# A change to a kernel

A Trainium2 kernel in Tile. Each change is traced through the code before it is run; then its result is given, and at the end why.

## The inputs

From the reference program:

~~~python
D_MODEL = 1024
BATCH = 1
SEQ = 256
DEPTH = 2
PLE_DIM = 256
DIFF_HEADS = 8
DIFF_HEAD_DIM = 64
DIFF_V_DIM = 2 * DIFF_HEAD_DIM
MLA_HEADS = 8
MLA_Q_RANK = 384
MLA_KV_RANK = 256
MLA_NOPE_DIM = 64
MLA_ROPE_DIM = 32
MLA_V_DIM = 64
ROPE_THETA = 10000.0
REL_BUCKETS = 32
REL_MAX_DIST = 128
DENSE_FF = 2816
N_EXPERTS = 8
TOP_K = 2
EXPERT_FF = 3584
EXPERT_BLOCK = 128
Q_BLOCK = 128
EPS = 1e-5
DEEPNORM_ALPHA = (2.0 * DEPTH) ** 0.25
DEEPNORM_BETA = (8.0 * DEPTH) ** -0.25
N_DENSE = (DEPTH + 1) // 2
N_MOE = DEPTH // 2
DIFF_Q_COLS = DIFF_HEADS * 2 * DIFF_HEAD_DIM
DIFF_K_COLS = DIFF_HEADS * 2 * DIFF_HEAD_DIM
DIFF_V_COLS = DIFF_HEADS * DIFF_V_DIM
GATE_COLS = 2 * D_MODEL
IN_SIZES = (DIFF_Q_COLS, DIFF_K_COLS, DIFF_V_COLS, MLA_Q_RANK, MLA_KV_RANK, MLA_ROPE_DIM, GATE_COLS)
IN_SPLIT_IDX = [sum(IN_SIZES[:j + 1]) for j in range(len(IN_SIZES) - 1)]
IN_COLS = sum(IN_SIZES)
D_FF = 2816
A_CHUNK = 128
A_GROUPS = 4
A_GROUP_DIM = 128
B_WINDOW = 128
C_HEADS = 4
def setup_inputs(seed=0):
    out = dict(first_inputs(seed))
    for name, value in second_inputs(seed + 1).items():
        if name != "x":
            out[name + "_2"] = value
    return out
def setup_inputs(seed=0):
    import zlib
    import numpy as np
    out = dict(_drawn_inputs(seed))
    spreads = {}
    factors = {'mla_kv_norm_g': 3.198, 'attn_sinks_2': 3.117, 'b_gate': 4.577}
    for name, (base, spread) in spreads.items():
        noise = np.random.default_rng([zlib.crc32(name.encode()), seed]).standard_normal(out[name].shape)
        drawn = base * np.exp(spread * noise) if base else spread * noise
        out[name] = __import__('jax').numpy.asarray(drawn.astype(out[name].dtype))
    for name, factor in factors.items():
        out[name] = (out[name] * factor).astype(out[name].dtype)
    return out
~~~

## The kernel

This version passes the check below. Parts that the changes do not touch are left out, as marked.

~~~python
import math
from contextlib import ExitStack, contextmanager
import numpy as np
import concourse.bacc as bacc
import concourse.bass as bass
import concourse.tile as tile
from concourse import mybir
from concourse.bass_utils import run_bass_kernel_spmd
F32 = mybir.dt.float32
F32R = mybir.dt.float32r
BF16 = mybir.dt.bfloat16
I32 = mybir.dt.int32
# ... lines 13 to 15 left out
P = 128
D = 1024
# ... lines 18 to 21 left out
LEAD = 2
SLOTS = 23
KV_BUFS = 4
STAGES = 8
TOA = 3
TOB = 3
EV_PRIO = 100
DA_EVERY = (2, 2)
# ... lines 30 to 38 stand in the diff
LEAD_START = 5
# ... lines 40 to 46 stand in the diff
DONE = "done"
def host_constants():
    c = {}
    i = np.arange(P)
    ident = np.eye(P, dtype=np.float32)
    causal = np.where(i[None, :] <= i[:, None], 0.0, NEG).astype(np.float32)
    cmask = np.concatenate([np.zeros((P, P), np.float32), causal], 1)
    upper = (i[:, None] < i[None, :]).astype(np.float32)
    iota = np.broadcast_to(i.astype(np.float32), (P, P))
    e = np.arange(8)
    tie = np.broadcast_to((e[None, :] < e[:, None]).astype(np.float32).reshape(1, 64), (P, 64))
    thr = [-1.0e9] + [float(n) for n in range(1, 17)]
    thr += [float(math.ceil(16.0 * 8.0 ** (j / 16.0))) for j in range(1, 16)]
# ... lines 60 to 65 left out
    c["c1"] = np.ascontiguousarray(
        np.concatenate([ident, cmask, upper, iota, tril, tie, thr, blk, inv], 1), dtype=np.float32)
# ... lines 68 to 71 left out
    for h in range(8):
        s = np.float32(2.0 ** -(h + 1))
        alibi.append(np.where(valid, -s * dist, NEG))
    c["alibi"] = np.ascontiguousarray(np.stack(alibi, 1), dtype=np.float32)
    dec = []
    for off in (0, P):
        rows = []
        for h in range(4):
# ... lines 80 to 82 left out
            rows.append(m * P ** -0.5)
        dec.append(np.stack(rows, 1))
# ... lines 85 to 88 left out
for _n, _w in (("ident", 128), ("cmask", 256), ("upper", 128), ("iota", 128), ("tril", 128), ("tie", 64),
# ... lines 90 to 95 left out
GAIN_AT = {}
# ... lines 97 to 119 left out
def weight_plan():
    out = []
    def add(key, name, idx, c0, c1):
        out.append((key, name, idx, c0, c1))
    def chunks(n):
        return [(c, min(c + 512, n)) for c in range(0, n, 512)]
    def full(key, name, idx, n):
        for ci, (a, b) in enumerate(chunks(n)):
            add((key, ci), name, idx, a, b)
    for i in range(2):
        for ci in range(6):
            add((i, "qkv", ci), "w_in", (i,), ci * 512, ci * 512 + 512)
        for ci in range(2):
# ... lines 133 to 142 left out
        for ci in range(2):
            add((i, "pp", ci), "w_ple_proj", (i,), ci * 512, ci * 512 + 512)
        for ci in range(2):
            add((i, "pg", ci), "w_ple_gate", (i,), ci * 512, ci * 512 + 512)
        if i == 0:
            for ci, (a, b) in enumerate(chunks(2816)):
# ... lines 149 to 153 left out
    for l in range(2):
        def ffn(tag, wi, wo):
            for ci, (a, b) in enumerate(chunks(2816)):
# ... lines 157 to 164 left out
        for bi, br in enumerate(("a", "b", "c")):
# ... lines 166 to 174 left out
def weight_groups(shapes):
    out = []
    end = {}
    for key, name, idx, c0, c1 in weight_plan():
        if key is None:
            out.append(None)
# ... lines 181 to 185 left out
        for k in range(0, kc, step):
            lk = min(step, kc - k)
            at = end.get(name, 0)
            g.append((at, k, lk))
            end[name] = at + P * lk * n
        out.append((key, name, idx, c0, n, kc, g))
# ... lines 192 to 197 left out
        for at, k, lk in groups:
# ... lines 199 to 209 left out
def chunk_loads(name, n, kc, groups):
    out = []
    per = part_rows(n)
    for at, k, rows in groups:
        units = [(kk, min(per, rows - kk), k + kk, n, kc, kk + per >= rows) for kk in range(0, rows, per)]
        out.append(((name, at, rows, n), units))
    return out
class Stream:
# ... lines 218 to 226 left out
        self.held = {False: 0, True: 0}
        self.pin = True
        self.raw = {}
        self.ready = {}
    def unit(self, key, li, kk, sk, k0, n, kc, last):
        self.index.setdefault(key, []).append(len(self.splits))
        self.splits.append((li, kk, sk, k0, n, kc, last))
    def add(self, key, name, n, kc, groups):
        assert key not in self.index
        for load, units in chunk_loads(name, n, kc, groups):
            self.loads.append((load, None))
            for u in units:
                self.unit(key, len(self.loads) - 1, *u)
    def add_experts(self):
        self.experts_from = len(self.splits)
        for r in ORDER:
            for u in range(UNITS):
                ci = min(u // 4, 7)
                self.loads.append((u, r))
                self.unit((r, ci), len(self.loads) - 1, None, 2, 2 * (u - 4 * ci), 512, 8 if ci < 7 else 28, True)
    def split_pool(self, li):
        return self.loads[li][1] is not None and self.loads[li][0] % 2 == 1
    def load(self, parts=1):
# ... lines 250 to 254 left out
        if self.held[w] == (SPLIT_BUFS if w else RAW_BUFS) or rank is not None and rank not in self.m.expert:
# ... lines 256 to 263 left out
            r = self.m.praw.tile([P, 2048], F32, name="raw", tag="raw")
        if rank is None:
            name, at, rows, n = what
            r = r[:, :rows * n].rearrange("p (k n) -> p k n", k=rows)
            src = self.m.I[name][at:at + P * rows * n].rearrange("(p k n) -> p k n", p=P, k=rows)
            q = rows // parts
            for j in range(0, rows, q):
# ... lines 271 to 274 left out
        self.raw[li] = r
# ... lines 276 to 279 left out
    def ahead(self, j, n):
        while n and j + 1 < len(self.splits):
            j += 1
            n -= self.splits[j][1] is not None
        return j
    def need(self, idx):
        m = self.m
        nc = m.nc
        while self.next_split <= min(idx, len(self.splits) - 1):
            j = self.next_split
            li, kk, sk, k0, n, kc, last = self.splits[j]
            if kk is None:
# ... lines 292 to 314 left out
class Thread:
    def __init__(self, m):
        self.m = m
        self.later = []
    def defer(self, fn, after=2):
        self.later.append([after, fn])
# ... lines 321 to 325 left out
    def flush(self):
        while self.later:
            self.later.pop(0)[1]()
# ... lines 329 to 331 left out
        ps = m.pmm.tile([P, 512], F32, name="mm", tag="mm")
# ... lines 333 to 348 left out
    def gemm_slots(self, key, x64, x32=None):
        m = self.m
        ps = m.pmm.tile([P, 512], F32, name="mm", tag="mm")
        ps2 = m.aux(name="mm32") if x32 is not None else None
        for s in m.stream.index[key]:
            yield s
            li, _, sk, k0, n, kc, _ = m.stream.splits[s]
# ... lines 356 to 374 left out
class Model:
    def __init__(self, tc, I, out, stop=None):
        self.tc = tc
        self.nc = tc.nc
        self.I = I
# ... lines 380 to 404 left out
    def side(self, gen, every):
        h = [gen, every, 0]
        self.sides.append(h)
        return h
# ... lines 409 to 423 left out
    def drain(self, h):
        while h[0] is not None:
            self.side_step()
    def run_pair(self, g0, g1):
        S = self.stream
        def nxt(g):
# ... lines 430 to 473 left out
    def A(self, shape, dtype=F32, name="a"):
        return self.pa.tile(shape, dtype, name=name, tag="A")
    def st(self, shape, dtype=F32, name="st"):
        return self.pst.tile(shape, dtype, name=name, tag="st")
    def kvt(self, shape, dtype=F32, name="kv"):
        return self.pkv.tile(shape, dtype, name=name, tag="kv")
    def sm(self, n, dtype=F32, name="sm"):
        return self.psm.tile([P, n], dtype, name=name, tag="sm")
# ... lines 482 to 487 left out
    def rsqrt(self, v, n, eps, pre=None):
        nc = self.nc
        a = self.sm(n, name="rsv")
        nc.vector.tensor_scalar(out=a, in0=v, scalar1=eps, scalar2=None, op0=OP.add)
        g = self.sm(n, I32, name="rsg")
        nc.vector.tensor_scalar(out=g, in0=a.bitcast(I32), scalar1=-0.5, scalar2=float(0x5F1FFFF9), op0=OP.mult,
                                op1=OP.add)
        y = g.bitcast(F32)
        for c1, c0 in ((-0.703952253, 0.703952253 * 2.38924456), (-0.50000012, 1.50000036)):
            t = self.sm(n, name="rst")
            if n == 1:
                nc.vector.scalar_tensor_tensor(out=t, in0=y, scalar=a[:, 0:1], in1=y, op0=OP.mult, op1=OP.mult)
            else:
                nc.vector.tensor_tensor(out=t, in0=y, in1=y, op=OP.mult)
                nc.vector.tensor_tensor(out=t, in0=t, in1=a, op=OP.mult)
            nc.vector.tensor_scalar(out=t, in0=t, scalar1=c1, scalar2=c0, op0=OP.mult, op1=OP.add)
            z = self.sm(n, name="rsy")
            nc.vector.tensor_tensor(out=z, in0=y, in1=t, op=OP.mult)
            y = z
        return y
    def meansq(self, st, n=1):
        nc = self.nc
        mv = self.sm(2, name="mv")
# ... lines 511 to 515 left out
    def T(self, src, k0, nk, gain=None, scale=None, dst=None):
        nc = self.nc
        tp = self.aux((P, 4, P), name="tp")
# ... lines 519 to 540 left out
    def Tplain(self, src, cols, width, dst, on_act, pin=False):
        nc = self.nc
        tp = self.aux((P, 4, P), name="tp")
        for j, c in enumerate(cols):
            i = nc.tensor.transpose(tp[:width, j, :], c, self.ident)
            if pin:
                self.tc.keep_in_program_order(i)
        n = len(cols)
        if on_act:
            nc.scalar.copy(dst, tp[:width, :n, :])
        else:
            nc.vector.tensor_copy(dst, tp[:width, :n, :])
# ... lines 553 to 569 left out
        nc, I = self.nc, self.I
        c1 = self.pc.tile([P, C1_W], F32, name="c1")
        self.c1 = c1
        self.ident = c1[:, :P]
# ... lines 574 to 595 left out
    def setup_side(self):
        nc, I = self.nc, self.I
# ... lines 598 to 603 left out
        self.iota = cc("iota")
        self.tril = cc("tril")
        self.tie = cc("tie")
        for _ in range(SETUP_WAIT):
# ... lines 608 to 614 left out
        rw = sf("router").rearrange("p (k e) -> p k e", k=8)
# ... lines 616 to 624 left out
        for i in range(2):
            r0, _ = GAIN_AT["diff_subln_g"]
# ... lines 627 to 662 left out
        for part in (p1, p2, p3):
# ... lines 664 to 687 left out
        self.part = {2: (self.upper[:, 64:65], self.tril[:, 64:65], self.tril[:, 64:65])}
# ... lines 689 to 693 left out
        self.part[4] = (pm[:, 0:1], pm[:, 1:2], pm[:, 2:3])
# ... lines 695 to 744 left out
    def softmax_rows(self, s_ps, bias, rows, mx, sums, keys, init=None):
# ... lines 746 to 756 left out
    def diff_attention(self, t, i, qT, kTs, vs, o):
        nc = self.nc
        nk = t + 1
        G = 4 // nk
        n = 8 // G
        keys = nk * P
        st = [{} for _ in range(n)]
# ... lines 764 to 773 left out
        def soft(g):
# ... lines 775 to 778 left out
            rows = [(d["s"][m][:, hh, :], self.bias[t](g * G + hh), d["a"][m][:, hh, :], m * G + hh)
# ... lines 780 to 798 left out
                    nc.tensor.transpose(d["tp"][:, hh * nk + kb, :], d["a"][0][:, hh, kb * P:(kb + 1) * P], self.ident)
# ... lines 800 to 825 left out
        rs = self.rsqrt(m2, 8, 1e-5)
# ... lines 827 to 831 left out
    def plain_attention(self, t, score_mm, bias, v_of, oT, nh, banks, init=None, sink=None):
# ... lines 833 to 835 left out
        G = per * banks
        n = nh // G
        keys = nk * P
        st = [{} for _ in range(n)]
# ... lines 840 to 846 left out
        def soft(g):
# ... lines 848 to 851 left out
            rows = []
# ... lines 853 to 880 left out
                        nc.tensor.transpose(d["tp"][b][:, j * nk + kb, :], d["a"][b][:, j, kb * P:(kb + 1) * P],
                                            self.ident)
# ... lines 883 to 908 left out
    def layernorm(self, z, st, g, b, stats=None):
        nc = self.nc
        x = self.A([P, D], F32, name="xln")
        def centre(c, w):
            s = slice(c * 256, (c + w) * 256)
            nc.vector.scalar_tensor_tensor(out=x[:, s], in0=z[:, s], scalar=mv[:, 0:1], in1=g[:, s], op0=OP.subtract,
                                           op1=OP.mult)
        if stats is not None:
            mv, rs = stats
            centre(0, 2)
        else:
            mv = self.sm(2, name="mv")
            nc.vector.bn_aggr(mv, st)
            centre(0, 2)
            rs = self.rsqrt(mv[:, 1:2], 1, 1e-5)
        def piece(c):
            if c == 2:
                centre(2, 2)
            s = slice(c * 256, c * 256 + 256)
            nc.vector.scalar_tensor_tensor(out=x[:, s], in0=x[:, s], scalar=rs[:, 0:1], in1=b[:, s], op0=OP.mult,
                                           op1=OP.add)
        return x, piece
    def ln_T(self, th, x, piece, gain=None):
        xg = [self.A([P, 2, 4, P], F32R, name="tg"), None]
        with self.tc.high_priority(offset=EV_PRIO):
# ... lines 934 to 961 left out
    def thread1(self, t):
        nc, I = self.nc, self.I
        th = Thread(self)
# ... lines 965 to 971 left out
        for i in range(2):
# ... lines 973 to 990 left out
            if t == 0 and i == 0:
                self.drain(self.t5)
# ... lines 993 to 1052 left out
            def toa(c):
                self.drain(da)
# ... lines 1055 to 1060 left out
            def start_mla():
# ... lines 1062 to 1067 left out
                ma[0] = self.side(self.plain_attention(t, smm, lambda g, j, b: mk, vof, obT, 8, 1), MA_EVERY[t])
            th.defer(start_mla, 1)
# ... lines 1070 to 1073 left out
            th.flush()
# ... lines 1075 to 1078 left out
            def tob():
                self.drain(ma[0])
            th.flush()
            th.defer(tob, TOB)
            yield from gate((i, "gb", 1), bgb, tb, 1)
            th.flush()
# ... lines 1085 to 1087 left out
            def tm(c):
                mg[c] = self.T(m, 4 * c, 4, scale=0.5)
            for ci in range(2):
# ... lines 1091 to 1095 left out
                th.flush()
                th.defer(lambda ci=ci: tm(ci), 1)
# ... lines 1098 to 1102 left out
            for ci in range(2):
                if ci == 1:
                    th.flush()
                    th.defer(lambda: self.T(pt, 0, 2, dst=ptT), 2)
# ... lines 1107 to 1109 left out
                if ci == 0 or t == 0:
                    nc.vector.bn_stats(bs[:, ci, :], z[:, s])
            th.flush()
            def norm():
                if t == 1:
                    nc.vector.bn_stats(bs[:, 1, :], z[:, 512:])
                x, piece = self.layernorm(z, bs, lg, lb)
                piece(0)
                piece(1)
                return x, piece
            if t == 0:
                x, piece = norm()
# ... lines 1122 to 1127 left out
            if t == 1:
                yield (BRK, 2)
                x, piece = norm()
            yield BRK
            xg = self.ln_T(th, x, piece)
            xT = tview(xg)
            if i == 1:
                th.defer(lambda: self.router(t, xT), 2)
                self.XM[t] = x
            z = self.A([P, D], F32, name="z2")
            for ci in range(2):
# ... lines 1139 to 1141 left out
                nc.scalar.activation(w, ps, AF.Tanh, scale=0.5)
                nc.vector.scalar_tensor_tensor(out=e[:, s], in0=w, scalar=1.0, in1=e[:, s], op0=OP.add, op1=OP.mult)
                nc.scalar.activation(z[:, s], x[:, s], AF.Copy, scale=ALPHA)
                nc.vector.scalar_tensor_tensor(out=z[:, s], in0=e[:, s], scalar=0.5, in1=z[:, s], op0=OP.mult,
                                               op1=OP.add)
            if i == 1:
                self.XA[t] = z
# ... lines 1149 to 1153 left out
            for ci in range(2):
# ... lines 1155 to 1157 left out
                if ci == 0 or t == 0:
                    nc.vector.bn_stats(bs[:, ci, :], z[:, s])
            if t == 1:
                yield (BRK, 2)
            x, piece = norm()
            yield BRK
            xg = self.ln_T(th, x, piece)
    def ffn_up(self, th, ka, kb, xT, rstd, n=2816):
        nc = self.nc
        hg = []
        for ci, c0 in enumerate(range(0, n, 512)):
# ... lines 1169 to 1171 left out
            nc.scalar.activation(sl[:, :w], ps[:, :w], AF.Silu, scale=(1.0 if rstd is None else rstd[0][:, 0:1]))
            ps = yield from th.gemm(kb + (ci,), xT)
            h = self.st([P, 512], name="h")
            if rstd is None:
# ... lines 1176 to 1179 left out
            hg.append(None)
            def tr(ci=ci, h=h, w=w):
                hg[ci] = self.T(h, 0, w // P)
            th.defer(tr, 2)
        return hg
    def router(self, t, xT):
# ... lines 1186 to 1194 left out
        if t == 1:
            self.route = self.side(self.routing(), 1)
    def rank_of(self, v, out):
# ... lines 1198 to 1200 left out
        other = v[:, None, :].to_broadcast([P, 8, 8])
        mine = v[:, :, None].to_broadcast([P, 8, 8])
# ... lines 1203 to 1207 left out
    def routing(self):
        nc = self.nc
        lg = self.lg
        rank = self.pc.tile([P, 2, 8], F32, name="rank")
# ... lines 1212 to 1214 left out
        top = self.pc.tile([P, 2, 2, 8], F32, name="top")
        val = self.pc.tile([P, 2, 2], F32, name="topv")
        for k in range(2):
            nc.vector.tensor_scalar(out=top[:, k], in0=rank, scalar1=float(k), scalar2=None, op0=OP.is_equal)
# ... lines 1219 to 1224 left out
        self.tab = self.pc.tile([P, 3, 2, 8], F32, name="tab")
# ... lines 1226 to 1237 left out
        self.erank = self.pc.tile([P, 8], F32, name="erank")
        self.rank_of(cnt, self.erank)
        byr = self.st([P, 8, 8], name="byr")
        ix = self.iota[:, :8]
        nc.vector.tensor_tensor(out=byr, in0=self.erank[:, None, :].to_broadcast([P, 8, 8]),
                                in1=ix[:, :, None].to_broadcast([P, 8, 8]), op=OP.is_equal)
        tm = self.st([P, 8, 8], name="rte")
        nc.vector.tensor_tensor(out=tm, in0=byr, in1=ix[:, None, :].to_broadcast([P, 8, 8]), op=OP.mult)
        er = self.sm(8, name="er")
        nc.vector.tensor_reduce(out=er, in_=tm, axis=AX.X, op=OP.add)
        self.eid = self.pc.tile([P, 8], I32, name="eid")
# ... lines 1249 to 1252 left out
        for r in ORDER:
            reg(r)
            if r == ORDER[0]:
# ... lines 1256 to 1261 left out
        for k in range(2):
            nc.vector.tensor_tensor(out=top[:, k], in0=top[:, k],
                                    in1=g[:, 2 * k:2 * k + 2][:, :, None].to_broadcast([P, 2, 8]), op=OP.mult)
# ... lines 1265 to 1267 left out
        self.rtab = self.pc.tile([P, 3, 2, 8], F32, name="rtab")
        tm = self.st([P, 6, 8, 8], name="rtm")
        nc.vector.tensor_tensor(out=tm, in0=byr[:, None, :, :].to_broadcast([P, 6, 8, 8]),
                                in1=al[:, :, None, :].to_broadcast([P, 6, 8, 8]), op=OP.mult)
        nc.vector.tensor_reduce(out=self.rtab.rearrange("p a t r -> p (a t) r"), in_=tm, axis=AX.X, op=OP.add)
        tm = self.st([P, 8, 8], name="rtc")
        nc.vector.tensor_tensor(out=tm, in0=byr, in1=cnt[:, None, :].to_broadcast([P, 8, 8]), op=OP.mult)
# ... lines 1275 to 1279 left out
        self.cmax = self.pc.tile([P, 1], I32, name="cmax")
# ... lines 1281 to 1283 left out
    def onehot(self, s, io, pos, sel):
        for t in range(2):
            self.nc.vector.tensor_scalar(out=s[:, t, :], in0=io, scalar1=pos(t), scalar2=sel(t), op0=OP.is_equal,
                                         op1=OP.mult)
    def gather_first(self):
        nc = self.nc
        s = self.st([P, 2, P], name="oh")
        self.onehot(s, self.iota, lambda t: self.rtab[:, 0, t, 0:1], lambda t: self.rtab[:, 1, t, 0:1])
        yield
        x = self.A([P, 8, P], name="xs")
        gp = []
        for c in range(2):
            p = self.aux((P, 4, P), name="gp")
            for j in range(4):
                k = c * 4 + j
                for t in range(2):
                    nc.tensor.matmul(p[:, j, :], self.XM[t][:, k * P:(k + 1) * P], s[:, t, :], start=(t == 0),
                                     stop=(t == 1))
            gp.append(p)
# ... lines 1303 to 1341 stand in the diff
            ti = self.sm(1, I32, name="toki")
            nc.vector.tensor_scalar(out=ti, in0=tf, scalar1=float(n), scalar2=self.part[n][2], op0=OP.mult, op1=OP.add)
            rw = self.A([P, D // n], F32, name="rows")
            nc.gpsimd.indirect_dma_start(out=rw, out_offset=None,
# ... lines 1346 to 1367 stand in the diff
            if i == 7:
# ... lines 1369 to 1393 stand in the diff
            if not odd:
                h = self.st([P, 512], name="h")
                if ci == 6:
                    nc.gpsimd.memset(h[64:P, :], 0.0)
                if ci % 4 == 0:
                    hT.append(self.A([P, 2, 4, 2, 64], F32, name="hT"))
            sl = self.st([P, 512], name="sl")
# ... lines 1401 to 1407 stand in the diff
                    h2 = self.st([P, 512], name="h2")
                    if ci == 4:
                        nc.gpsimd.memset(h2[96:P, :], 0.0)
                a = self.st([P, 512], name="part")
                nc.scalar.copy(a[0:64, :], ps2[64:P, :])
                nc.vector.tensor_tensor(out=a[0:64, :], in0=ps2[0:64, :], in1=a[0:64, :], op=OP.add)
                sl = self.st([P, 512], name="sl")
# ... lines 1415 to 1426 stand in the diff
                y = self.A([P, 2, 512], F32R, name="y")
                nc.scalar.copy(y[:, 0, :], p)
                nc.vector.tensor_tensor(out=y[:, 1, :], in0=p, in1=y[:, 0, :].bitcast(F32), op=OP.subtract)
                ys.append(y)
        def scatter(c, t):
            p = self.aux(name="scp")
            for i, (y, sT) in enumerate(zip(ys, sTs)):
                for j in range(2):
# ... lines 1435 to 1444 stand in the diff
        tb = self.st([P, 6], F32, name="otab")
        ot = self.st([P, 3, 2, 8], name="ovt")
        s = self.kvt([P, 2, P], name="oh2")
        io = [self.iota, self.kvt([P, P], name="io2")]
        xg = [self.A([P, 4, P], name="oxe") for _ in range(2)]
        sT = self.A([P, 2, P], name="osT")
        hT = [self.A([P, 8, P], name="ohT") for _ in range(4)]
        wr = [self.A([P, 2, 256], name="owr") for _ in range(3)]
        sl = self.st([P, 256], name="sl")
        h = self.st([P, 256], name="h")
        y = self.st([P, 256], name="oy")
        rows = [self.A([P, D], F32, name="orows") for _ in range(2)]
        turn = [0]
        with tc.If(cnt > 64):
            for t in range(2):
                nc.sync.dma_start(rows[t], self.xrows[t * P:(t + 1) * P, :])
            nc.vector.tensor_scalar(out=io[1], in0=self.iota, scalar1=128.0, scalar2=None, op0=OP.add)
            off = self.sm(8, name="off")
            nc.vector.tensor_scalar(out=off, in0=self.erank, scalar1=float(BIG), scalar2=32.0, op0=OP.is_ge, op1=OP.mult)
            nc.vector.tensor_copy(ot, self.tab)
            nc.vector.tensor_tensor(out=ot[:, 0], in0=ot[:, 0], in1=off[:, None, :].to_broadcast([P, 2, 8]), op=OP.add)
            nc.vector.tensor_scalar(out=ot[:, 0], in0=ot[:, 0], scalar1=-96.0, scalar2=None, op0=OP.add)
            for e in range(8):
                nc.sync.dma_start(self.dtab[e], ot.rearrange("p a t e -> p e (a t)")[:, e, :])
            with tc.For_i(0, 8, 1) as e:
# ... lines 1470 to 1478 stand in the diff
        for c in range(2):
            p = self.aux((P, 4, P), name="gp")
            for j in range(4):
                k = c * 4 + j
                for t in range(2):
                    nc.tensor.matmul(p[:, j, :], rows[t][:, k * P:(k + 1) * P], s[:, t, :], start=(t == 0),
                                     stop=(t == 1))
            nc.scalar.copy(xg[c], p)
        self.Tplain(s, [s[:, t, :] for t in range(2)], P, sT, True)
        v = I["experts"].rearrange("e u p (c k n) -> e u p c k n", c=2, k=2)
        def prod(u0, c, n0, n, lhs):
            ps = self.pmm.tile([P, 512], F32, name="mm", tag="mm")
            for k in range(0, n, 2):
                r = wr[turn[0] % 3]
                turn[0] += 1
# ... lines 1494 to 1498 left out
        for ci in range(14):
# ... lines 1500 to 1505 left out
            self.Tplain(h, [h[:, j * P:(j + 1) * P] for j in range(2)], P, hT[ci // 4][:, (ci % 4) * 2:(ci % 4) * 2 + 2, :],
                        True)
        for ci in range(4):
            ps = prod(28, ci // 2, ci % 2 * 256, 28, lambda k: hT[k // 8][:, k % 8, :])
            nc.scalar.copy(y, ps[:, :256])
            for t in range(2):
                p = self.aux(name="scp")
                nc.tensor.matmul(p[:, :256], sT[:, t, :], y, start=True, stop=True)
                z = self.XA[t][:, ci * 256:(ci + 1) * 256]
                nc.vector.scalar_tensor_tensor(out=z, in0=p[:, :256], scalar=tb[:, 4 + t:5 + t], in1=z, op0=OP.mult,
                                               op1=OP.add)
    def setup2(self):
        I = self.I
        nc = self.nc
        al = []
        for c in range(2):
            a = self.A([P, 4, 256], F32, name="alibi")
            self.tc.keep_in_program_order(nc.sync.dma_start(a, I["alibi"][:, c * 4:c * 4 + 4, :]))
            al.append(a)
        self.alibi = lambda h: al[h // 4][:, h % 4, :]
        self.decay = self.A([P, 2, 4, P], F32, name="decay")
        self.tc.keep_in_program_order(nc.sync.dma_start(self.decay, I["decay"]))
    def rms_stats(self, x, cols=D):
        nc = self.nc
        n = cols // 512
        bs = self.sm(6 * n, name="bs2").rearrange("p (c s) -> p c s", c=n)
# ... lines 1532 to 1556 stand in the diff
            hg = yield from self.ffn_up(th, (l, tag, "a"), (l, tag, "b"), tview(xg), rs)
            return (yield from residual((l, tag, "o"), hg, 0.5, nxt, nxt is None))
        def residual(key, hg, scale, nxt, hurry=False):
            xg = [None, None]
            bs = self.sm(12, name="bs2").rearrange("p (c s) -> p c s", c=2)
            def tx(c):
                xg[c] = self.T(x, 4 * c, 4, gain=self.gain(*nxt))
            for ci in range(2):
                ps = yield from th.gemm((key, ci), tview(hg), hurry and ci == 1)
                s = slice(ci * 512, ci * 512 + 512)
                nc.vector.scalar_tensor_tensor(out=x[:, s], in0=ps, scalar=scale, in1=x[:, s], op0=OP.mult, op1=OP.add)
                if nxt is not None:
                    th.flush()
                    th.defer(lambda ci=ci: tx(ci), 1)
                nc.vector.bn_stats(bs[:, ci, :], x[:, s])
            return xg, self.rsqrt(self.meansq(bs), 1, 1e-6)
        xg = self.ln_T(th, x, piece, gain=self.gain("ffn1_norm_2", 0))
        rsb = []
        th.defer(lambda: rsb.append(self.rms_stats(x)), 2)
        for l in range(2):
            if t == 0:
                self.side(self.layer2_consts(l), 4)
            xg, rs = yield from ffn(l, "F1", xg, rsb if l == 0 else [rs], ("mix_norm_2", l))
            xT = tview(xg)
            r8 = self.sm(2, name="r8")
            nc.vector.tensor_scalar(out=r8[:, 0:1], in0=rs, scalar1=0.125, scalar2=None, op0=OP.mult)
            nc.vector.tensor_scalar(out=r8[:, 1:2], in0=rs, scalar1=0.5, scalar2=None, op0=OP.mult)
            lay = self.lay[l]
            uv = []
            for key in ("au", "av"):
# ... lines 1587 to 1589 left out
                nc.scalar.activation(z, ps, AF.Copy, scale=rs[:, 0:1])
# ... lines 1591 to 1593 left out
                nc.scalar.activation(q, q, AF.Tanh, scale=math.sqrt(2.0 / math.pi))
                nc.vector.scalar_tensor_tensor(out=z, in0=q, scalar=1.0, in1=z, op0=OP.add, op1=OP.mult)
                uv.append(z)
            ya = self.st([P, 512], name="ya")
            sa = self.side(self.gmlp(t, l, uv[0], uv[1], ya, lay), SA_EVERY)
            ps = yield from th.gemm((l, "bq"), xT)
            q = self.st([P, 512], name="bq")
            nc.scalar.activation(q.rearrange("p (j r d) -> p r j d", j=4, r=2),
                                 ps.rearrange("p (r j d) -> p r j d", r=2, j=4), AF.Copy, scale=r8[:, 0:1])
            bqT = self.st([P, 4, P], name="bqT")
            th.defer(lambda q=q, bqT=bqT: self.Tplain(q, [q[:, j * P:(j + 1) * P] for j in range(4)], P, bqT, True), 2)
            ps = yield from th.gemm((l, "bkv"), xT)
            bkv = self.kvt([P, 3, P], name="bkv")
            bk, bv, bkT = bkv[:, 0:1, :], bkv[:, 1, :], bkv[:, 2:3, :]
            nc.scalar.activation(bk[:, 0, :], ps[:, 0:128], AF.Copy, scale=rs[:, 0:1])
            nc.scalar.activation(bv, ps[:, 128:256], AF.Copy, scale=rs[:, 0:1])
# ... lines 1610 to 1612 left out
            def start_swa():
                self.Tplain(bk, [bk[:, 0, :]], P, bkT, True)
# ... lines 1615 to 1624 left out
                sb[0] = self.side(self.plain_attention(
# ... lines 1626 to 1628 left out
            th.defer(start_swa, 2)
            cqT = self.st([P, 4, P], name="cqT")
            ckT = self.kvt([P, 4, P], name="ckT")
            for key, dst in (("cq", cqT), ("ck", ckT)):
                ps = yield from th.gemm((l, key), xT)
                s = self.st([P, 512], name="cqk")
                nc.scalar.activation(s, ps, AF.Copy, scale=rs[:, 0:1])
                th.defer(lambda s=s, dst=dst: self.Tplain(s, [s[:, j * P:(j + 1) * P] for j in range(4)], P, dst,
# ... lines 1637 to 1639 left out
            for c in range(2):
                ps = yield from th.gemm((l, "cv%d" % c), xT)
                nc.scalar.activation(cv[:, 2 * c:2 * c + 2, :].rearrange("p h e -> p (h e)"), ps, AF.Copy,
                                     scale=rs[:, 0:1])
            gg = self.A([P, D], F32, name="gg")
            for c in range(2):
# ... lines 1646 to 1648 left out
                nc.scalar.activation(tg, ps, AF.Tanh, scale=r8[:, 1:2])
                nc.vector.scalar_tensor_tensor(out=gg[:, s], in0=tg, scalar=1.0, in1=ps, op0=OP.add, op1=OP.mult)
            sc = self.side(self.retention(t, l, cqT, gg, r8[:, 1:2]), SC_EVERY)
            m = self.A([P, D], F32, name="m")
            mg = [None, None]
            def tm(c, m=m, mg=mg):
                mg[c] = self.T(m, 4 * c, 4, scale=0.5)
            for bi, br in enumerate("abc"):
                bg = self.shared((l, "bg", br), lambda: self.bcast(I["b_gate_2"][l, bi * D:(bi + 1) * D]))
                tz = self.A([P, D], F32, name="tz")
                for ci in range(2):
# ... lines 1660 to 1662 left out
                    nc.vector.scalar_tensor_tensor(out=z, in0=ps, scalar=rs[:, 0:1], in1=bg[:, s], op0=OP.mult,
                                                   op1=OP.add)
                    nc.scalar.activation(tz[:, s], z, AF.Tanh, scale=0.5)
                if br == "a":
                    self.drain(sa)
                    yg = [self.T(ya, 0, 4, scale=0.5)]
                elif br == "b":
                    self.drain(sb[0])
                    yg = [ybT]
                else:
                    self.drain(sc)
                    g = self.gain("ret_gn_2", l)
                    yg = [self.T(gg, 0, 4, gain=g), self.T(gg, 4, 4, gain=g)]
                for ci in range(2):
# ... lines 1677 to 1686 left out
                    if br == "c":
                        th.flush()
                        th.defer(lambda ci=ci: tm(ci), 1)
            xg, rs = yield from residual((l, "WO"), mg, 1.0, ("ffn2_norm_2", l))
            if l == 1:
                fg = self.shared("fn", lambda: self.bcast(I["final_norm_2"]))
            xg, rs = yield from ffn(l, "F2", xg, [rs], ("ffn1_norm_2", 1) if l == 0 else None)
        for c in range(2):
            s = slice(c * 512, c * 512 + 512)
            nc.vector.tensor_tensor(out=x[:, s], in0=x[:, s], in1=fg[:, s], op=OP.mult)
            if c == 0:
                nc.scalar.activation(x[:, s], x[:, s], AF.Copy, scale=rs[:, 0:1])
            else:
                nc.vector.tensor_scalar(out=x[:, s], in0=x[:, s], scalar1=rs[:, 0:1], scalar2=None, op0=OP.mult)
            nc.sync.dma_start(self.out[0, t * P:(t + 1) * P, s], x[:, s])
    def layer2_consts(self, l):
        nc, I = self.nc, self.I
        d = self.lay[l] = {}
        if l == 0:
            for _ in range(2):
                yield
            self.setup2()
        d["vn"] = self.kvt([P, 512], name="vnb")
# ... lines 1710 to 1717 left out
        for _ in range(3):
            yield
        nc.vector.tensor_tensor(out=w, in0=w, in1=self.tril[:, None, :].to_broadcast([P, 4, P]), op=OP.mult)
        d["wT"] = self.kvt([P, 4, P], name="wsT")
        yield
        self.Tplain(w, [w[:, g, :] for g in range(4)], P, d["wT"], True)
        yield
        tp = self.aux(name="bstp")
        nc.tensor.transpose(tp[:, :4], bs, self.ident[:4, :4])
        nc.vector.tensor_copy(b, tp[:, :4])
        d["bs"] = b
    def gmlp(self, t, l, u, v, ya, lay):
        nc = self.nc
        bs = self.sm(6, name="vbs")
        nc.vector.bn_stats(bs, v)
        ms = self.meansq(bs)
        nc.vector.tensor_scalar(out=ms, in0=ms, scalar1=0.25, scalar2=None, op0=OP.mult)
        rs = self.rsqrt(ms, 1, 1e-6)
        nc.vector.tensor_scalar(out=rs, in0=rs, scalar1=0.5, scalar2=None, op0=OP.mult)
        yield
        nc.vector.scalar_tensor_tensor(out=v, in0=v, scalar=rs[:, 0:1], in1=lay["vn"], op0=OP.mult, op1=OP.mult)
# ... lines 1739 to 1748 left out
    def retention(self, t, l, qT, gg, rhalf):
# ... lines 1750 to 1752 left out
        for kb in range(nk):
# ... lines 1754 to 1756 left out
            sc.append(ps)
        yield
        sS = []
        for kb in range(nk):
            s = self.st([P, 4, P], name="rS")
            nc.vector.tensor_tensor(out=s, in0=sc[kb], in1=self.decay[:, t - kb], op=OP.mult)
            sS.append(s)
        yield
        for hp in range(2):
# ... lines 1766 to 1772 left out
            mv = self.sm(4, name="rmv").rearrange("p (h s) -> p h s", h=2)
            for hh in range(2):
                bs = self.sm(6, name="rbs")
                nc.vector.bn_stats(bs, ps[:, hh, :])
                nc.vector.bn_aggr(mv[:, hh, :], bs)
            va = self.sm(2, name="rva")
            nc.vector.tensor_copy(va, mv[:, :, 1])
            rs = self.rsqrt(va, 2, 1e-5)
            nc.vector.tensor_scalar(out=rs, in0=rs, scalar1=rhalf, scalar2=None, op0=OP.mult)
            for hh in range(2):
# ... lines 1783 to 1785 left out
                nc.vector.tensor_scalar(out=o, in0=ps[:, hh, :], scalar1=mv[:, hh, 0:1], scalar2=rs[:, hh:hh + 1],
# ... lines 1787 to 1789 left out
    def build(self, stop=None):
        tc = self.tc
        nc = self.nc
        with ExitStack() as cx:
            def pool(name, bufs, **kw):
                return cx.enter_context(tc.tile_pool(name=name, bufs=bufs, **kw))
            self.pc = pool("const", 1)
# ... lines 1797 to 1851 left out
~~~

## The check

Each version is built for the chip and then run in the instruction-level simulator with its race detector on. The run must end, and the outputs must be finite and agree with the reference within bounds. A version can fail by a data race, a semaphore race, a deadlock, NaN or inf, wrong values, a read of memory that it has not written, or a refusal by the build. The simulator fills memory that was never written with NaN and refuses most reads of bytes that still belong to an earlier tile. Tile gives a tile its slot at its first write; tiles of one tag take their slots in the order in which the code first writes them, while other ready work may be reordered; a deadlock over slots is found when the kernel is built.

## Change 1, to the kernel above

~~~diff
--- before.py
+++ after.py
@@ -30,9 +30,10 @@
 SA_EVERY = 2
 SB_EVERY = (2, 3)
 SC_EVERY = 4
-GA_EVERY = 2
-GATHER_AT = 2
-GATHER_WAIT = 5
+GROUP_AT = 3
+SCATTER_AT = 2
+BRANCH_AT = 5
+END_PRIO = 600
 MA_EVERY = (2, 2)
 SETUP_WAIT = 16
 LEAD_END = 5
@@ -40,7 +41,7 @@
 HURRY_AT = 3
 AHEAD = 5
 BIG = 5
-ORDER = (0, 5, 1, 6, 2, 7, 3, 4)
+ORDER = (0, 5, 1, 2, 6, 3, 4, 7)
 UNITS = 42
 BRK = "brk"
 HURRY = "hurry"
@@ -1303,39 +1304,40 @@
             yield
         nc.scalar.copy(x[:, 0:4, :], gp[0])
         nc.vector.tensor_copy(x[:, 4:8, :], gp[1])
-        self.sT0 = []
-        self.EX[0] = [[lambda k: x[:, k, 0:64], lambda k: x[:, k, 64:96]], self.sT0]
+        self.EX[0] = [[lambda k: x[:, k, 0:64], lambda k: x[:, k, 64:96]], []]
     def parts_of(self, r):
         return (2, 4) if r < BIG else (2,)
-    def slots(self, r, n):
-        nc = self.nc
-        w = P // n
-        s = self.st([P, 2, n, w], name="oh")
-        io = self.iota[:, None, 64 * (n // 4):64 * (n // 4) + w].to_broadcast([P, n, w])
-        self.onehot(s, io, lambda t: self.rtab[:, 0, t, r:r + 1], lambda t: self.rtab[:, 1, t, r:r + 1])
-        yield
+    def onehots(self, r):
+        out = []
+        for n in self.parts_of(r):
+            w = P // n
+            s = self.st([P, 2, n, w], name="oh")
+            io = self.iota[:, None, 64 * (n // 4):64 * (n // 4) + w].to_broadcast([P, n, w])
+            self.onehot(s, io, lambda t: self.rtab[:, 0, t, r:r + 1], lambda t: self.rtab[:, 1, t, r:r + 1])
+            out.append(s)
+        return out
+    def slots(self, r, hots):
+        nc = self.nc
         tp = self.aux((P, 4, P), name="ohp")
-        for t in range(2):
-            nc.tensor.transpose(tp[:, t, :], s[:, t].rearrange("p h n -> p (h n)"), self.ident)
-        yield
-        sT = self.kvt([P, 2, 2, P], F32R, name="ohT")
-        for c in range(2):
-            nc.scalar.activation(sT[:, c], tp[:, 0:2, :], AF.Copy, scale=self.part[n][c])
-        return tp, sT
-    def slots_first(self):
-        for n in self.parts_of(0):
-            _, sT = yield from self.slots(0, n)
-            self.sT0.append(sT)
-            yield
-    def gather(self, r):
-        nc = self.nc
-        xs, sTs, rows = [], [], []
-        for n in self.parts_of(r):
-            tp, sT = yield from self.slots(r, n)
+        sTs = []
+        for i, s in enumerate(hots):
+            for t in range(2):
+                self.tc.keep_in_program_order(
+                    nc.tensor.transpose(tp[:, 2 * i + t, :], s[:, t].rearrange("p h n -> p (h n)"), self.ident))
+        for i, n in enumerate(self.parts_of(r)):
+            sT = self.kvt([P, 2, 2, P], F32R, name="ohT")
+            for c in range(2):
+                nc.scalar.activation(sT[:, c], tp[:, 2 * i:2 * i + 2, :], AF.Copy, scale=self.part[n][c])
             sTs.append(sT)
+        return tp, sTs
+    def gather(self, r, hots):
+        nc = self.nc
+        tp, sTs = self.slots(r, hots)
+        rows = []
+        for i, n in enumerate(self.parts_of(r)):
             w = self.st([P, 2, P], name="tokw")
             for t in range(2):
-                nc.vector.scalar_tensor_tensor(out=w[:, t, :], in0=self.iota, scalar=float(t * P), in1=tp[:, t, :],
+                nc.vector.scalar_tensor_tensor(out=w[:, t, :], in0=self.iota, scalar=float(t * P), in1=tp[:, 2 * i + t, :],
                                                op0=OP.add, op1=OP.mult)
             tf = self.sm(1, name="tokf")
             nc.vector.tensor_reduce(out=tf, in_=w.rearrange("p t n -> p (t n)"), axis=AX.X, op=OP.add)
@@ -1346,22 +1348,20 @@
                                          in_=self.xrows[:, :].rearrange("t (h n) -> (t h) n", h=n),
                                          in_offset=bass.IndirectOffsetOnAxis(ap=ti[:, 0:1], axis=0))
             rows.append(rw)
-            yield
-        for _ in range(GATHER_WAIT):
-            yield
-        for n, rw in zip(self.parts_of(r), rows):
-            m = 8 // n
-            x = self.A([P, m, n, P // n], F32, name="xs")
-            self.Tplain(rw, [rw[:, j * P:(j + 1) * P] for j in range(m)], P, x.rearrange("p j h n -> p j (h n)"), True)
-            xs.append(lambda k, x=x, m=m: x[:, k % m, k // m, :])
-            yield
-        self.EX[r] = [xs, sTs]
+        def turn():
+            xs = []
+            for n, rw in zip(self.parts_of(r), rows):
+                m = 8 // n
+                x = self.A([P, m, n, P // n], F32, name="xs")
+                self.Tplain(rw, [rw[:, j * P:(j + 1) * P] for j in range(m)], P, x.rearrange("p j h n -> p j (h n)"),
+                            False, True)
+                xs.append(lambda k, x=x, m=m: x[:, k % m, k // m, :])
+            self.EX[r] = [xs, sTs]
+        return turn
     def moe(self):
         self.drain(self.route)
-        self.xbs = self.pc.tile([P, 2, 4, 6], F32, name="xbs")
-        self.side(self.slots_first(), GA_EVERY)
+        self.xbs = self.pc.tile([P, 2, 2, 6], F32, name="xbs")
         self.run_one(self.experts())
-        self.overflow()
     def experts(self):
         th = Thread(self)
         for i, r in enumerate(ORDER):
@@ -1369,25 +1369,32 @@
                 I = self.I
                 self.lnf = [self.bcast(I["ln_ffn_g"][1]), self.bcast(I["ln_ffn_b"][1])]
             yield from self.one_expert(th, r, ORDER[i + 1] if i < 7 else None)
-        th.flush()
+        with self.tc.high_priority(offset=END_PRIO):
+            th.flush()
     def add_rows(self, t, a, b, p, r):
         nc = self.nc
         z = self.XA[t][:, a:b]
         nc.vector.scalar_tensor_tensor(out=z, in0=p, scalar=self.rtab[:, 2, t, r:r + 1], in1=z, op0=OP.mult,
                                        op1=OP.add)
         if r == ORDER[-1]:
-            for c in range(a // 256, b // 256):
-                nc.vector.bn_stats(self.xbs[:, t, c, :], self.XA[t][:, c * 256:(c + 1) * 256])
+            nc.vector.bn_stats(self.xbs[:, t, a // 512, :], z)
     def one_expert(self, th, r, nxt):
         nc = self.nc
         xs, sTs = self.EX.pop(r)
         big = len(xs) > 1
         hT = []
-        side = None
+        group = []
+        hots = []
+        turn = []
         if big:
             h2T = self.A([P, 2, 4, 4, 32], F32, name="h2T")
-        def later(n, h, d):
-            th.defer(lambda: self.Tplain(h, [h[:, q * P:(q + 1) * P] for q in range(4)], P, d, True, True), n)
+        def later(h, d):
+            group.append(lambda: self.Tplain(h, [h[:, q * P:(q + 1) * P] for q in range(4)], P, d, True, True))
+        def middle():
+            if r == ORDER[0]:
+                sTs.extend(self.slots(r, self.onehots(r))[1])
+            if nxt is not None:
+                turn.append(self.gather(nxt, hots))
         for ci in range(7):
             ps, ps2 = yield from th.gemm_slots((r, ci), *xs)
             odd = ci % 2
@@ -1401,7 +1408,7 @@
             nc.scalar.activation(sl[64:P, :], ps[0:64, :], AF.Silu)
             nc.vector.tensor_tensor(out=h[odd * 64:odd * 64 + 64, :], in0=sl[64:P, :], in1=ps[64:P, :], op=OP.mult)
             if odd or ci == 6:
-                later(2, h, hT[-1][:, ci // 2 % 2].rearrange("p q c n -> p q (c n)"))
+                later(h, hT[-1][:, ci // 2 % 2].rearrange("p q c n -> p q (c n)"))
             if big:
                 q = ci % 4
                 if q == 0:
@@ -1415,12 +1422,21 @@
                 nc.scalar.activation(sl[32:64, :], a[0:32, :], AF.Silu)
                 nc.vector.tensor_tensor(out=h2[q * 32:q * 32 + 32, :], in0=sl[32:64, :], in1=a[32:64, :], op=OP.mult)
                 if q == 3 or ci == 6:
-                    later(3, h2, h2T[:, ci // 4].rearrange("p q c n -> p q (c n)"))
-            if ci == GATHER_AT and nxt is not None:
-                side = self.side(self.gather(nxt), GA_EVERY)
+                    later(h2, h2T[:, ci // 4].rearrange("p q c n -> p q (c n)"))
+            if ci == 2 and nxt is not None:
+                hots = self.onehots(nxt)
+            if ci in (3, 6):
+                if ci == 3:
+                    group.append(middle)
+                elif nxt is not None:
+                    group.append(lambda: turn[0]())
+                th.defer(lambda g=group: [f() for f in g], GROUP_AT)
+                group = []
         hk = [lambda k: hT[k // 16][:, k // 8 % 2, k % 4, k // 4 % 2, :]]
         if big:
             hk.append(lambda k: h2T[:, k // 16, k % 4, k // 4 % 4, :])
+        if nxt is None:
+            th.defer(self.overflow, BRANCH_AT)
         ys = []
         for p in (yield from th.gemm_slots((r, 7), *hk)):
             if p is not None:
@@ -1435,10 +1451,7 @@
                     self.tc.keep_in_program_order(nc.tensor.matmul(
                         p, sT[:, c, t, :], y[:, j, :], start=(i + j == 0), stop=(i == len(ys) - 1 and j == 1)))
             self.add_rows(t, c * 512, c * 512 + 512, p, r)
-        for n, (c, t) in enumerate(((0, 0), (0, 1), (1, 0), (1, 1))):
-            th.defer(lambda c=c, t=t: scatter(c, t), 2 + n // 2)
-        if side is not None:
-            self.drain(side)
+        th.defer(lambda: [scatter(c, t) for t in range(2) for c in range(2)], SCATTER_AT)
     def overflow(self):
         nc, tc, I = self.nc, self.tc, self.I
         cnt = nc.values_load(self.cmax[0:1, 0:1], min_val=0, max_val=256)
@@ -1470,9 +1483,6 @@
                 nc.sync.dma_start(tb, self.dtab[bass.ds(e, 1)].rearrange("a p n -> (a p) n"))
                 for u in range(2):
                     self.further(e, io[u], tb, s, rows, xg, sT, hT, wr, sl, h, y, turn)
-            for t in range(2):
-                for c in range(4):
-                    nc.vector.bn_stats(self.xbs[:, t, c, :], self.XA[t][:, c * 256:(c + 1) * 256])
     def further(self, e, io, tb, s, rows, xg, sT, hT, wr, sl, h, y, turn):
         nc, I = self.nc, self.I
         self.onehot(s, io, lambda t: tb[:, t:t + 1], lambda t: tb[:, 2 + t:3 + t])
@@ -1532,25 +1542,14 @@
         for c in range(n):
             nc.vector.bn_stats(bs[:, c, :], x[:, c * 512:(c + 1) * 512])
         return self.rsqrt(self.meansq(bs), 1, 1e-6)
-    def moe_stats(self, t):
-        nc = self.nc
-        if t == 0:
-            mv = self.sm(4, name="mv4").rearrange("p (t s) -> p t s", t=2)
-            va = self.sm(2, name="va")
-            for u in range(2):
-                nc.vector.bn_aggr(mv[:, u, :], self.xbs[:, u])
-            nc.vector.tensor_copy(va, mv[:, :, 1])
-            rs = self.rsqrt(va, 2, 1e-5)
-            self.mst = (mv, rs)
-        mv, rs = self.mst
-        return mv[:, t, :], rs[:, t:t + 1]
     def thread2(self, t):
         nc, I = self.nc, self.I
         th = Thread(self)
         z = self.XA[t]
-        x, piece = self.layernorm(z, None, *self.lnf, stats=self.moe_stats(t))
-        piece(0)
-        piece(1)
+        with self.tc.high_priority(offset=END_PRIO if t == 0 else 0):
+            x, piece = self.layernorm(z, self.xbs[:, t], *self.lnf)
+            piece(0)
+            piece(1)
         if t == 1:
             yield BRK
         def ffn(l, tag, xg, rs, nxt):
~~~

### Trace

1. Hunks in order.
- Constants: `GA_EVERY`, `GATHER_AT`, `GATHER_WAIT` go; `GROUP_AT = 3`, `SCATTER_AT = 2`, `BRANCH_AT = 5`, `END_PRIO = 600` arrive.
- `ORDER` becomes (0, 5, 1, 2, 6, 3, 4, 7); the last expert is rank 7, not rank 4.
- `gather_first`: `sT0` becomes an anonymous list in `EX[0]`.
- `onehots`, `slots`, `gather`: no longer generators; one PSUM tile `ohp` (P, 4, P) holds both parts at index `2 * i + t`; tags `st` (oh, tokw), `kv` (ohT), `A` (rows, xs); `turn` is returned as a closure.
- `moe`: `xbs` becomes [P, 2, 2, 6]; the `slots_first` side and the trailing `overflow()` go.
- `experts`: final flush under high priority.
- `add_rows`: one `bn_stats` over 512 columns.
- `one_expert`: transposes, `middle` and `turn` are grouped at ci 3 and 6; `overflow` is deferred into the last expert's down gemm; four scatters form one deferred call.
- `overflow`: `bn_stats` inside the `If` removed.
- `moe_stats` removed; `thread2` calls `layernorm` with `xbs[:, t]`.

2. Is `ohp` indexed in range? For n parts (2, 4): i = 0 writes 0, 1; i = 1 writes 2, 3. Four times 128 fp32 is 2048 bytes, one bank. The readers use `tp[:, 2 * i:2 * i + 2, :]` and `tp[:, 2 * i + t, :]`, the same slices. The input `s[:, t]` is n·w = 128 columns for both n. These are transposes with no accumulation; the Trainium skill ("PSUM — Partial Sum Buffer") states that several transposes packed in one bank are fine because clearing bits leaves data. ScalarE and VectorE both read this tile, and Tile serializes two engines on one bank within a tensor. A small rank writes and reads only indices 0 and 1.

3. When do deferred groups run? The unit count follows from `add_experts`: `ci = min(u // 4, 7)` gives 4 units to each of ci 0 to 6 and 14 units (u = 28 to 41) to ci 7. The countdown of `later` (lines 321 to 325) and its call in `gemm_slots` are left out. With one count per unit, the group deferred after ci 3 runs near unit 3 of ci 4, the group after ci 6 near unit 3 of ci 7.

4. Does the down gemm read `hT` before it is written? The first group writes `hT[0][:, 0]` (ci 1), `hT[0][:, 1]` (ci 3) and `h2T[:, 0]`, covering k = 0 to 15. The second writes `hT[1][:, 0]` (ci 5), `hT[1][:, 1]` (ci 6) and `h2T[:, 1]`, covering k = 16 to 27. Units of ci 7 carry `k0 = 2 * (u - 28)`: 0, 2, ..., 26. k = 16 is the ninth unit, six units after a delay of 3. The destination view `hT[-1][...]` is evaluated at the `later` call, so it binds the right tile, and `g=group` binds the list before `group = []`.

5. Closures. `hots` is rebound at ci 2 in `one_expert`; `middle` reads it later through the closure and sees the new list. `turn` is filled by `middle` during ci 4 and read by `turn[0]()` during ci 7. `turn` sets `EX[nxt]` before `one_expert(nxt)` pops it. For rank 0, `sTs` is the same list object that `sTs.extend` fills during ci 4, well before `scatter` zips it with `ys`. For rank 7, `nxt` is None and `middle` does nothing.

6. Tag `kv`, 4 slots (`KV_BUFS`, assuming the omitted pool line uses it). Live `ohT` tiles at each `middle`: rank 0: own 2 plus rank 5's 1 = 3, and rank 6: own 1 plus rank 3's 2 = 3. Rank 5: rank 0's were read by the scatter at unit 2 of ci 0; 1 + 2 = 3. Rank 1: 2 + 2 = 4. Rank 2: 2 + 1. Rank 3: 2 + 2 = 4. Rank 4: 2 + 1. Rank 7 with `overflow`: 1 + `oh2` + `io2` = 3. The peak equals 4 and is never exceeded.

7. Tag `st`, 8 slots if `STAGES` sizes it. `h` of ci 0/1 now lives until ci 4, unit 3. Big expert with big successor (rank 1): at the end of ci 3, long-lived tiles are h, h, h2 and two `oh` = 5, plus transients `sl`, `part`, `sl`, freed by readers already issued: 8 at most. The group then frees three, the transposes free both `oh`, and `tokw` takes two. For rank 0: h, h, h2, one `oh`, then the Tplains free three before `onehots(0)` adds two. In `overflow`: otab, ovt, sl, h, oy, five; rank 7's `h` tiles were consumed at count 3, before count 5. No cycle appears.

8. Tag `A`, 23 slots if `SLOTS` sizes it. `overflow` takes xg 2, osT 1, ohT 4, owr 3, orows 2 = 12. Held outside it during rank 7's down gemm: XA 2, lnf 2 if `bcast` uses `A`, hT 2, possibly xs of rank 7, totalling about 19. Making the last expert small keeps `h2T` out. Stream buffers use the `raw` and `w` tags. Other holders lie in omitted lines.

9. PSUM around the moved `If`. Rank 7's `ps` (tag `mm`) holds an open group across the block, while `prod` allocates `mm` tiles inside it. Two live tiles never share a bank, so `start=True` inside the block clears another bank's bits. Rank 7 has no `ps2`. This needs at least two `mm` slots; the pool line is omitted. The passing code keeps `ps` being read while the next gemm starts and runs two threads on that tag, which points to more than one slot but is not proof.

10. Are the statistics still right without the in-branch `bn_stats`? `overflow` is traced at count 5 of ci 7; rank 7's scatters are deferred after that gemm and run in `th.flush()`. So `further` adds into `XA` first, then rank 7's `add_rows`, then `bn_stats`. Rank 4's scatter ran at count 2 of rank 7's ci 0. All adds go read-modify-write through the tracked `XA` tiles. `add_rows` is called with (0, 512) and (512, 1024), so `a // 512` is 0 or 1, for t = 0, 1: all four entries of `xbs` are written. `rms_stats` already issues `bn_stats` on 512 columns, and the builder accepts that width. `bn_aggr(mv, st)` receives [P, 2, 6], the shape `bs` has in `norm`. Epsilon is 1e-5 on both paths.

11. Does the new order change results? `add_experts`, `reg(r)` and `experts` all iterate `ORDER`; `ORDER[0]` stays 0. Capacity depends on rank against `BIG`, not position. `lnf` is loaded at i == 7, before `thread2`. `turn` now copies PSUM to SBUF on VectorE, fp32 to fp32, which is legal. Pinned transposes are traced in an order consistent with their inputs: `onehots` precede `slots`, and the indirect DMA precedes `turn` by about twelve units.

12. Weighing. No fault follows from the printed lines. The open risks are slot deadlocks at build (`st` and `kv` reach their limits exactly; `mm` and `A` across the `If`) and the branch sitting inside an open accumulation. The riskiest new access is `bn_stats(self.xbs[:, t, a // 512, :], z)` without a refresh after overflow; `th.defer(self.overflow, BRANCH_AT)` placed before the ci 7 gemm closes it. The forecast is a pass, with deadlock the likeliest alternative.

Verdict before the run: it passes the check (chance of passing: 66 in 100).

### Result

The version deadlocked.

~~~text
DeadlockException: Deadlock detected!
Tile mm_12815 (needed by I-12759, BassTileConditionalBlock from kernel.py::1471) is waiting for a slot of tag 'mm' (without tag= or offset=, a tile's tag is its name) of pool 'mm' (bufs=3); only 1 of that tag's slots is held (by mm_12663), but this control-flow block can't start until as many are free as its body uses.
Tile w_14427 (needed by I-14428, InstTensorCopy from kernel.py::302) is waiting for a slot of tag 'w' (without tag= or offset=, a tile's tag is its name) of pool 'w' (bufs=5); all of that tag's slots are held by w_14137, w_14140, w_14145, w_14287, w_14292.
Tile raw_14290 (needed by I-14291, InstDMACopy from kernel.py::272) is waiting for a slot of tag 'raw' (without tag= or offset=, a tile's tag is its name) of pool 'raw' (bufs=5); all of that tag's slots are held by raw_14143, raw_14164, raw_14182, raw_14200, raw_14218.
If the tiles on a line above must be live at the same time, raise bufs= for their tag or give some of them another tag.
  line 1848, in kernel: nc, arrays = build(inputs)
  line 1844, in build: with tile.TileContext(nc) as tc:
~~~

## Trying a fix

The block at line 1471, `with tc.If(cnt > 64):`, waits for `mm` slots. The pool has 3 and one is held by `mm_12663`, likely rank 7's ci 7 `ps`. Each `prod` call makes a new `mm` tile, and `further` makes 4 such calls in its last loop alone, so the body asks for all 3 while 2 are free. `th.defer(self.overflow, BRANCH_AT)` puts the block inside that accumulation, whose reader must follow it. Step 9 asked for only two slots. The `w` and `raw` lines likely show loads queued behind the block. The body must need at most two slots. Two tiles made before the `If` and taken in turn by `prod` supply this and keep the branch where the change put it. Calling `overflow` after the gemm would undo that.

~~~diff
--- before.py
+++ after.py
@@ -1469,4 +1469,5 @@
         rows = [self.A([P, D], F32, name="orows") for _ in range(2)]
         turn = [0]
+        acc = [self.pmm.tile([P, 512], F32, name="mm", tag="mm") for _ in range(2)]
         with tc.If(cnt > 64):
             for t in range(2):
@@ -1483,6 +1484,6 @@
                 nc.sync.dma_start(tb, self.dtab[bass.ds(e, 1)].rearrange("a p n -> (a p) n"))
                 for u in range(2):
-                    self.further(e, io[u], tb, s, rows, xg, sT, hT, wr, sl, h, y, turn)
-    def further(self, e, io, tb, s, rows, xg, sT, hT, wr, sl, h, y, turn):
+                    self.further(e, io[u], tb, s, rows, xg, sT, hT, wr, sl, h, y, turn, acc)
+    def further(self, e, io, tb, s, rows, xg, sT, hT, wr, sl, h, y, turn, acc):
         nc, I = self.nc, self.I
         self.onehot(s, io, lambda t: tb[:, t:t + 1], lambda t: tb[:, 2 + t:3 + t])
@@ -1498,5 +1499,6 @@
         v = I["experts"].rearrange("e u p (c k n) -> e u p c k n", c=2, k=2)
         def prod(u0, c, n0, n, lhs):
-            ps = self.pmm.tile([P, 512], F32, name="mm", tag="mm")
+            ps = acc[0]
+            acc.reverse()
             for k in range(0, n, 2):
                 r = wr[turn[0] % 3]
~~~

The body now names two `mm` tiles, and with `mm_12663` that makes exactly the 3 slots of the pool. They are first written inside the block, as `wr`, `h` and `y` already are, and reuse is ordered by their readers. If the left-out lines keep three products live, a value would be overwritten, but `sl` and `h` suggest a pair. The main risk is a second slot shortage, for example in the pool behind `aux`, though the message names none for the block. Chance of passing: 77 in 100.

The patched version passed the check.

The run confirms that the block can start beside the held `ps` once its body names two `mm` tiles; the patched version was not run on a chip. The patch cures the fault for the check and keeps the deferral. It gives up a third rotating tile for the products. That two tiles suffice in the left-out lines was a guess. Calling `overflow` between the last gemm's loop and the deferral of `scatter` would also put it where that gemm holds no `mm` slot, but this was not run and takes the branch out of the gemm.

## Why change 1 failed

A control-flow block starts only when as many slots are free as its body uses, and the message states this rule. A tile held across the block therefore must leave that many over, when it is freed only by work that must follow the block. Before the change `self.overflow()` followed `run_one`, so no gemm was open and no slot of this tag was held by one.

On a chip. The build stops while the instructions are being ordered, so no program exists and nothing reaches a chip.

The trace in hindsight. Step 9 reached the place and set its bound too low: "This needs at least two `mm` slots". It assumed that the block's `mm` tiles could rotate through one spare slot beside the held `ps`. The question to ask was whether the block can start while `ps` holds a slot that is freed only after it. The pool line is left out, but a body that makes more `mm` tiles than a small pool has slots makes one held slot enough for a cycle.

Steps 6 to 8 counted tiles of `overflow` against the outside holders, but step 9 made no such count for the `mm` tiles of the body.

Step 12 did list `mm` across the `If` among its open risks, but weighed it without that count.

It also credited the early deferral with keeping the statistics right. The patched version keeps that order: `overflow` still comes before the last scatters and their `bn_stats`. The lines that compute `cmax` are left out, and the pass does not show that the block's body was exercised.

To carry over. When a change moves a `tc.If` block into the middle of other work, check for each pool tag that the body uses whether tiles held across the block are freed only by instructions that must follow it, and whether they leave fewer slots than the body uses. As the message puts it, the block can't start until as many slots are free as its body uses, which can be the whole pool.
